# A change to a kernel

A Trainium2 kernel in Tile for eight cores. Each change is traced through the code before it is run; then its result is given, and at the end why.

## The inputs

From the reference program:

~~~python
D_MODEL = 1024
BATCH = 1
SEQ = 1024
DEPTH = 1
N_MIXERS = 2
N_FNET_LAYERS = (DEPTH + N_MIXERS - 1) // N_MIXERS
N_SSD_LAYERS = DEPTH // N_MIXERS
LN_EPS = 1e-5
DEEPNORM_ALPHA = (2.0 * DEPTH) ** 0.25
DEEPNORM_BETA = (8.0 * DEPTH) ** -0.25
FN_WIDTH = D_MODEL
FN_GROUPS = 8
FN_GROUP_DIM = FN_WIDTH // FN_GROUPS
SSM_EXPAND = 2
D_INNER = SSM_EXPAND * D_MODEL
HEAD_DIM = 64
N_SSM_HEADS = D_INNER // HEAD_DIM
SSM_GROUPS = 8
HEADS_PER_GROUP = N_SSM_HEADS // SSM_GROUPS
D_STATE = 128
SSM_CONV = 5
CHUNK = 128
CONV_DIM = D_INNER + 2 * SSM_GROUPS * D_STATE
D_IN_PROJ = D_INNER + CONV_DIM + 2 * N_SSM_HEADS
D_FF = 2816
FF_CONV = 3
kernel_name = "bidir_fnet_ssd_hybrid_deepnorm"
~~~

The reference program's inputs, by name, type and shape, before any split over the cores:

~~~text
x: bfloat16 [1, 1024, 1024]
emb_ln_g: bfloat16 [1024]
emb_ln_b: bfloat16 [1024]
fn_w_in: bfloat16 [1, 1024, 1024]
fn_b_in: bfloat16 [1, 1024]
fn_w_out: bfloat16 [1, 1024, 1024]
fn_b_out: bfloat16 [1, 1024]
ssd_w_in: bfloat16 [0, 1024, 6208]
ssd_conv_w: bfloat16 [0, 5, 4096]
ssd_conv_b: bfloat16 [0, 4096]
ssd_a_log_fwd: bfloat16 [0, 32]
ssd_a_log_bwd: bfloat16 [0, 32]
ssd_dt_bias_fwd: bfloat16 [0, 32]
ssd_dt_bias_bwd: bfloat16 [0, 32]
ssd_d: bfloat16 [0, 32]
ssd_norm_g: bfloat16 [0, 2048]
ssd_w_out: bfloat16 [0, 2048, 1024]
ln_tok_g: bfloat16 [1, 1024]
ln_tok_b: bfloat16 [1, 1024]
ff_w_up: bfloat16 [1, 1024, 5632]
ff_conv_w: bfloat16 [1, 3, 5632]
ff_conv_b: bfloat16 [1, 5632]
ff_w_down: bfloat16 [1, 2816, 1024]
ln_ffn_g: bfloat16 [1, 1024]
ln_ffn_b: bfloat16 [1, 1024]
~~~

## The kernel

This version passes the check below.

~~~python
import math
from contextlib import ExitStack
import numpy as np
import ml_dtypes
import concourse.bass as bass
from concourse import mybir
from concourse.libnrt import PhysicalAddress, get_dma_mask_from_physical, logical_to_physical_core_id
BF = mybir.dt.bfloat16
F32 = mybir.dt.float32
ALU = mybir.AluOpType
ACTF = mybir.ActivationFunctionType
ENG = mybir.EngineType
G = [list(range(8))]
ALPHA = 2.0 ** 0.25
EPS = 1e-5
N = 1024
NS = 129
FS = 352
KP = [128, 128, 96]
KO = [0, 4, 1, 5, 2, 6, 3, 7]
PC = [(0, 1), (1, 2), (2, 4), (4, 6), (6, 8)]
def input_shard_spec():
    return {}
def _tables():
    rows = np.zeros((8, 128), np.int64)
    for t in range(8):
        rows[t, 0:64] = 64 * t + np.arange(64)
        rows[t, 64:128] = 961 - 64 * t + np.arange(64)
    rows[0, 127] = 512
    n = rows.reshape(-1)
    tab = np.zeros((8, N, NS), np.float64)
    rs = np.zeros((8, NS), np.float64)
    for c in range(8):
        k = 64 * c + np.arange(64)
        ph = 2 * np.pi * ((n[:, None] * k[None, :]) % N) / N
        tab[c, :, 0:64] = np.cos(ph)
        tab[c, :, 65:129] = np.sin(ph)
    tab[0, :, 64] = np.where(n % 2 == 0, 1.0, -1.0) - 1.0
    rs[0, 0] = N
    rs[0, 64] = -N
    tab /= 32.0
    rs /= 32.0
    t = tab.reshape(8, 8, 128, NS).transpose(0, 2, 1, 3).reshape(8, 128, 8 * NS)
    r = np.broadcast_to(rs[:, None, :], (8, 128, NS))
    t = np.concatenate([t, r], axis=2).reshape(8 * 128, 9 * NS)
    c = np.arange(128)
    ph = 2 * np.pi * ((c[:, None] * c[None, :]) % 128) / 128
    s = 1 / math.sqrt(128.0)
    ct = np.concatenate([np.cos(ph) * s, np.sin(ph) * s, -np.sin(ph) * s, np.eye(128)], axis=1)
    pm = np.concatenate([0.5 * (c[:, None] % 64 == c[None, :] % 64), 0.25 * (c[:, None] % 32 == c[None, :] % 32)],
                        axis=1).astype(np.float32)
    sel = np.zeros((8, 8, 6 * 128 + NS + 8), np.float64)
    sel[:, 0, 0:128] = 1.0
    sel[:, 1, 128:256] = ALPHA
    sel[:, 3, 128:256] = 1.0
    sel[:, 4, 256:384] = 1.0
    sel[:, 5, 384:512] = ALPHA
    sel[:, 6, 512:640] = 1.0
    sel[:, 7, 640:768] = 1.0
    sel[:, 2, 768:768 + NS] = rs
    sel[:, :, 768 + NS:] = np.eye(8)
    bf = ml_dtypes.bfloat16
    return t.astype(bf), ct.astype(bf), pm, sel.reshape(64, -1).astype(bf)
def kernel(tc, ins, outs):
    nc = tc.nc
    V, S, P, T, SY = nc.vector, nc.scalar, nc.gpsimd, nc.tensor, nc.sync
    x = ins["x"][0]
    w_in = ins["fn_w_in"][0]
    w_out = ins["fn_w_out"][0]
    w_up = ins["ff_w_up"][0]
    w_dn = ins["ff_w_down"][0]
    cw = ins["ff_conv_w"][0]
    cb = ins["ff_conv_b"][0]
    out = outs[0][0]
    t_np, ct_np, pm_np, sel_np = _tables()
    seq_tab = nc.inline_tensor(t_np, name="seq_tab")
    ch_tab = nc.inline_tensor(ct_np, name="ch_tab")
    pm_tab = nc.inline_tensor(pm_np, name="pm_tab")
    sel_tab = nc.inline_tensor(sel_np, name="sel_tab")
    def dep(a, b, why):
        tc.add_manual_dep(a.ins, b.ins.name,
                          mybir.DependencyInfo(mybir.DependencyClass.Sync, mybir.DependencyReason.DATA), reason=why)
    with (
        tc.sbuf_pool(name="sb", bufs=1) as sb,
        tc.sbuf_pool(name="wk", bufs=2) as wk,
        tc.sbuf_pool(name="st", bufs=4) as st,
        tc.manual_schedule(),
        ExitStack() as es,
    ):
        tab = sb.tile([128, 9, NS], BF, name="tab")
        ctab = sb.tile([128, 3, 128], BF, name="ctab")
        idt = sb.tile([128, 128], BF, name="idt")
        pmt = sb.tile([128, 2, 128], F32, name="pmt")
        sel = sb.tile([128, 6 * 128 + NS + 9], BF, name="sel")
        xo = sb.tile([128, 1024], BF, name="xo")
        xt = sb.tile([128, 8, 1024], BF, name="xt")
        tabs = sb.tile([128, 8, NS], BF, name="tabs")
        csb = sb.tile([128, NS], BF, name="csb")
        nones = sb.tile([128, 128], BF, name="nones")
        bfix = sb.tile([128, 8, 2], F32, name="bfix")
        rows8 = sb.tile([128, 1024], BF, name="rows8")
        cwt = sb.tile([4, 2, FS], BF, name="cwt")
        wi = sb.tile([128, 8, 1024], BF, name="wi")
        wo = sb.tile([128, 2, 8, 512], BF, name="wo")
        wu = sb.tile([128, 8, 2, FS], BF, name="wu")
        wd = [xt, sb.tile([128, 8, 1024], BF, name="wd1"), sb.tile([128, 6, 1024], BF, name="wd2")]
        dm = sb.tile([128, 512], BF, name="dm")
        mhalf = sb.tile([128, 1], F32, name="mhalf")
        hown = sb.tile([128, 2, 8, 64], BF, name="hown")
        hA = [sb.tile([128, 8, b - a, 64], BF, name=f"hA{i}") for i, (a, b) in enumerate(PC)]
        hB = [sb.tile([128, 8, 4, 64], BF, name=f"hB{i}") for i in range(2)]
        gsend = [[sb.tile([KP[p], 8, 64], BF, name=f"gs{h}{p}") for p in range(3)] for h in range(2)]
        grecv = [[sb.tile([128, 8, 64], BF, name=f"gr{h}{p}") for p in range(2)] for h in range(2)]
        gr4 = [sb.tile([128, 9, 64], BF, name=f"gr4{h}") for h in range(2)]
        gr5 = [sb.tile([128, 11, 64], BF, name=f"gr5{h}") for h in range(2)]
        yb = [[sb.tile([128, 512], BF, name=f"y{p}{gv}") for gv in range(2)] for p in range(2)]
        y45 = [sb.tile([128, 512], BF, name=f"y{i}") for i in (4, 5)]
        wp = sb.tile([128, 8, 192], BF, name="wp")
        cw45 = sb.tile([128, 2, 4], F32, name="cw45")
        wx5 = sb.tile([128, 1], F32, name="wx5")
        tx5 = sb.tile([128, 1], F32, name="tx5")
        ec = sb.tile([128, 9], F32, name="ec")
        q128 = sb.tile([128, 128], F32, name="q128")
        epst = sb.tile([128, 1], F32, name="epst")
        hl = sb.tile([128, 6], F32, name="hl")
        oA = sb.tile([128, 8, 512], BF, name="oA")
        oB = [sb.tile([128, 8, 256], BF, name=f"oB{i}") for i in range(2)]
        g0bc = sb.tile([128, 1024], BF, name="g0bc")
        g2h = sb.tile([128, 512], BF, name="g2h")
        b2h = sb.tile([128, 512], BF, name="b2h")
        g2q = sb.tile([128, 256], BF, name="g2q")
        b2q = sb.tile([128, 256], BF, name="b2q")
        so = sb.tile([128, 2], F32, name="so")
        stall = sb.tile([128, 8, 2], F32, name="stall")
        V.memset(rows8[:].bitcast(F32), 0.0)
        V.memset(sel[:].bitcast(F32), 0.0)
        V.memset(mhalf[:], -0.5)
        V.memset(ec[:], 0.0)
        V.memset(ec[:, 1::3], EPS / ALPHA ** 2)
        V.memset(epst[:], EPS)
        V.memset(q128[:], 1 / 128)
        def load_pair(m, eng=SY):
            eng.dma_start(out=xt[0:64, 2 * m:2 * m + 2, :],
                          in_=x[128 * m:128 * m + 128, :].rearrange("(a p) d -> p a d", p=64))
            if m == 0:
                eng.dma_start(out=xt[64:128, 1, :], in_=x[897:961, :])
                eng.dma_start(out=xt[64:127, 0, :], in_=x[961:1024, :])
                eng.dma_start(out=xt[127:128, 0, :], in_=x[512:513, :])
            else:
                if m == 3:
                    eng.dma_start(out=idt[:], in_=ch_tab[:, 384:512])
                b = 961 - 64 * (2 * m + 1)
                eng.dma_start(out=xt[64:128, 2 * m:2 * m + 2, :][:, ::-1, :],
                              in_=x[b:b + 128, :].rearrange("(a p) d -> p a d", p=64))
        vecs = ["emb_ln_g", "emb_ln_b", "fn_b_in", "fn_b_out", "ln_tok_g", "ln_tok_b", "ln_ffn_g", "ln_ffn_b"]
        def load_row(i):
            src = ins[vecs[i]][:] if i < 2 else ins[vecs[i]][0]
            P.dma_start(out=rows8[i:i + 1, :], in_=src.rearrange("(a b) -> a b", a=1))
        P.dma_start(out=xt[0:64, 2:4, :], in_=x[128:256, :].rearrange("(a p) d -> p a d", p=64))
        for i in range(8):
            load_row(i)
        P.dma_start(out=xt[64:128, 2:4, :][:, ::-1, :], in_=x[769:897, :].rearrange("(a p) d -> p a d", p=64))
        pid = SY.partition_id()
        pida = S.partition_id()
        SY.dma_start(out=xo[0:64, :], in_=x[bass.ds(pid * 64, 64), :])
        SY.dma_start(out=xo[127:128, :], in_=x[bass.ds(1024 - ((pid + 7) % 8 + 1) * 64, 1), :])
        S.dma_start(out=xo[64:127, :], in_=x[bass.ds(961 - pida * 64, 63), :])
        S.preload_act_table_set("sqrt_and_others")
        load_pair(2)
        S.dma_start(out=tab[:], in_=seq_tab[bass.ds(pida * 128, 128), :].rearrange("p (a b) -> p a b", b=NS))
        S.dma_start(out=sel[0:8, 0:6 * 128 + NS + 8], in_=sel_tab[bass.ds(pida * 8, 8), :])
        S.dma_start(out=cwt[0:3, :, :],
                    in_=cw.rearrange("t (g f) -> t g f", g=2)[:, :, bass.ds(pida * FS, FS)])
        S.dma_start(out=cwt[3:4, :, :],
                    in_=cb.rearrange("(a g f) -> a g f", a=1, g=2)[:, :, bass.ds(pida * FS, FS)])
        for m in (3, 0):
            load_pair(m)
        for k in range(8):
            SY.dma_start(out=wi[:, k, :], in_=w_in[k * 128:(k + 1) * 128, :])
        SY.dma_start(out=ctab[:], in_=ch_tab[:, 0:384].rearrange("p (a b) -> p a b", b=128))
        for q in range(4):
            SY.dma_start(out=wo[:, 0, 2 * q:2 * q + 2, :],
                         in_=w_out[q * 256:(q + 1) * 256, 0:512].rearrange("(k p) f -> p k f", p=128))
        for c in range(2):
            for a, b in ((0, 4), (4, 8)) if c == 0 else ((0, 4), (4, 6), (6, 8)):
                SY.dma_start(out=wo[:, 1, a:b, c * 256:(c + 1) * 256],
                             in_=w_out[a * 128:b * 128, 512 + c * 256:768 + c * 256]
                             .rearrange("(k p) f -> p k f", p=128))
        wup = w_up.rearrange("(k p) (g f) -> p k g f", p=128, g=2)
        for k in range(8):
            SY.dma_start(out=wu[:, k, :, :], in_=wup[:, k, :, bass.ds(pid * FS, FS)])
        g2r, b2r = (ins[n][0:1, :] for n in ("ln_ffn_g", "ln_ffn_b"))
        for m, gd, bd in ((64, g2h, b2h), (32, g2q, b2q)):
            for q in range(128 // m):
                for dst, src in ((gd, g2r), (bd, b2r)):
                    SY.dma_start(out=dst[q * m:q * m + m, :],
                                 in_=src[:, q * 8 * m:(q + 1) * 8 * m].to_broadcast([m, 8 * m]))
        SY.dma_start(out=pmt[:], in_=pm_tab[:, :].rearrange("p (a b) -> p a b", a=2))
        V.memset(csb[:], 0.0)
        V.memset(nones[:], -1.0)
        V.memset(oB[0][:].bitcast(F32), 0.0)
        V.memset(dm[:].bitcast(F32), 0.25)
        ident = idt[:]
        def rstd_of(r, ve):
            P.tensor_tensor(r, ve, mhalf[:], ALU.pow)
        sc = sb.tile([128, 8, 8], F32, name="sc")
        scw = sb.tile([128, 6, 4], F32, name="scw")
        YT = sb.tile([128, 8, NS], BF, name="YT")
        HT = sb.tile([128, 9, NS], BF, name="HT")
        fT = sb.tile([128, 8, 128], BF, name="fT")
        r1 = sb.tile([128, 1024], BF, name="r1")
        xoh = sb.tile([128, 1024], BF, name="xoh")
        xh1 = sb.tile([128, 1024], BF, name="xh1")
        rsf = sb.tile([128, 2], F32, name="rsf")
        so6 = st.tile([128, 2, 6], F32, name="s6")
        for i in range(2):
            V.bn_stats(so6[:, i, :], xo[:, i * 512:(i + 1) * 512])
        mvo = st.tile([128, 2], F32, name="mv")
        V.bn_aggr(mvo[:], so6[:].rearrange("p a b -> p (a b)"))
        veo = st.tile([128, 1], F32, name="ve")
        V.tensor_scalar(veo[:], mvo[:, 1:2], EPS, None, ALU.add)
        sob = so[:].bitcast(BF)
        stb = stall[:].rearrange("p a b -> p (a b)").bitcast(BF).rearrange("p (a b) -> p a b", b=4)
        V.tensor_copy(sob[:, 2:3], mvo[:, 0:1])
        V.tensor_tensor(sob[:, 3:4], mvo[:, 0:1], sob[:, 2:3], ALU.subtract)
        with tc.collective(replica_groups=G, shared_outs=[stall[:]], sems=1) as cc:
            rstd_of(so[:, 0:1], veo[:])
            inc = cc.remote_dma_broadcast_einops(stall[:], so[:], remote_sem=cc.sems[0], repeat="R p f -> S p R f")
            cc.wait_inc(cc.sems[0], inc, acquire=[stall[:]])
        shared = [t[:] for t in hA + hB + grecv[0] + grecv[1] + gr4 + gr5 + [oA] + oB]
        cc = es.enter_context(tc.collective(replica_groups=G, shared_outs=shared, sems=22))
        with tc.psum_pool(name="pa", bufs=1) as pa:
            def bank(tag, dt=F32):
                return pa.tile([128, 512 if dt is F32 else 1024], dt, name="b" + tag, tag=tag)
            def warm(dst, n, rhs=None):
                for _ in range(n):
                    T.matmul(dst, dm[:, 0:128], dm[:] if rhs is None else rhs, start=True, stop=True,
                             skip_group_check=True)
            zw = bank("Z0")
            def yslot(t, j):
                return t[j // 3][:, (j % 3) * NS:(j % 3 + 1) * NS]
            def bview(t, n=3):
                return t[:, 0:n * NS].rearrange("p (a c) -> p a c", c=NS)
            def bcast(tag, l, h):
                z = bank(tag)
                T.matmul(z[:], l, rows8[:, h * 512:(h + 1) * 512], start=True, stop=True)
                return z
            warm(zw[:], 9)
            ps1 = bank("H0")
            for k in range(8):
                T.matmul(ps1[:, k * 2:k * 2 + 2], rows8[:, k * 128:(k + 1) * 128], sel[:, 768 + NS:770 + NS],
                         start=True, stop=True, skip_group_check=True)
            z0 = [bcast(t, sel[:, 0:128], h) for h, t in enumerate(("H1", "H2"))]
            z = [bank("Z0"), bank("Z1")]
            T.matmul(z[0][:], sel[:, 128:256], rows8[:, 0:512], start=True, stop=False)
            T.matmul(z[1][:, 0:256], sel[:, 128:256], rows8[:, 512:768], start=True, stop=False)
            Yp = [bank(f"Y{i}") for i in range(3)]
            cps = bank("H0")
            order = [4, 5, 2, 3, 6, 7, 0, 1]
            for i, s in enumerate(order):
                if i in (2, 5):
                    S.activation(tabs[:, s, :], tab[:, s, :], ACTF.Copy, scale=stall[:, s, 0:1])
                else:
                    V.tensor_scalar(tabs[:, s, :], tab[:, s, :], stall[:, s, 0:1], None, ALU.mult)
            V.tensor_scalar(xoh[:], xo[:], mvo[:, 0:1], so[:, 0:1], ALU.subtract, ALU.mult)
            V.tensor_copy(rsf[:], tab[:, 8, 0:65:64])
            V.tensor_copy(sc[:, :, 0:2], ps1[:, 0:16].rearrange("p (a b) -> p a b", b=2))
            for h in range(2):
                S.copy(g0bc[:, h * 512:(h + 1) * 512], z0[h][:])
                V.scalar_tensor_tensor(r1[:, h * 512:(h + 1) * 512], xoh[:, h * 512:(h + 1) * 512], ALPHA,
                                       g0bc[:, h * 512:(h + 1) * 512], ALU.mult, ALU.mult)
            for i, s in enumerate(order):
                for d in range(8):
                    T.matmul(yslot(Yp, d), xt[:, s, d * 128:(d + 1) * 128], tabs[:, s, :],
                             start=(i == 0 and d % 3 == 0), stop=(i == 7), skip_group_check=True)
                if i == 3:
                    for j, q in enumerate(order):
                        T.matmul(cps[0:2, 0:NS], stb[:, q, 2:4], tabs[:, q, :], start=(j == 0), stop=(j == 7))
                    V.tensor_copy(csb[0:2, :], cps[0:2, 0:NS])
                    V.tensor_tensor(csb[32:34, :], cps[0:2, 0:NS], csb[0:2, :], ALU.subtract)
                if i == 6:
                    for d in range(8):
                        T.matmul(yslot(Yp, d), nones[:], csb[:], start=False, stop=False, skip_group_check=True)
            Hp = [bank(f"H{j}") for j in range(3)]
            for c in range(8):
                T.matmul(yslot(Hp, c)[:, 0:65:64], rows8[:, c * 128:(c + 1) * 128], sel[:, 768:833:64],
                         start=(c % 3 == 0), stop=False, skip_group_check=True)
            for j in range(2):
                V.tensor_scalar(bfix[:, :, j], sc[:, :, 1], rsf[:, j:j + 1], None, ALU.mult)
            def yevac(a, b):
                V.tensor_tensor(YT[:, a:b, :], Yp[a // 3][:, a % 3 * NS:(a % 3 + b - a) * NS]
                                .rearrange("p (a c) -> p a c", c=NS),
                                sc[:, a:b, 0:1].to_broadcast([128, b - a, NS]), ALU.mult)
            def yfix(sl):
                V.tensor_tensor(YT[:, sl, 0:65:64], YT[:, sl, 0:65:64], bfix[:, sl, :], ALU.add)
            for d in (3, 4, 5):
                S.activation(YT[:, d, :], yslot(Yp, d), ACTF.Copy, scale=sc[:, d, 0:1])
            yevac(0, 1)
            yfix(slice(0, 1))
            yevac(1, 3)
            yfix(slice(1, 3))
            yfix(slice(3, 6))
            yevac(6, 8)
            yfix(slice(6, 8))
            for zz, cs in ((z[0][:], slice(0, 512)), (z[1][:, 0:256], slice(512, 768))):
                T.matmul(zz, ident, r1[:, cs], start=False, stop=False)
            for k, c in [(k, c) for k in range(6) for c in range(8)] + \
                    [(k, c) for cs in ((0, 1, 2), (3, 4, 5), (6, 7)) for k in range(6, 8) for c in cs]:
                T.matmul(yslot(Hp, c), wi[:, k, c * 128:(c + 1) * 128], YT[:, k, :],
                         start=False, stop=(k == 7), skip_group_check=True)
            S.copy(HT[:, 0:3, :], bview(Hp[0]))
            V.memset(oB[1][:].bitcast(F32), 0.0)
            V.tensor_copy(HT[:, 3:6, :], bview(Hp[1]))
            S.copy(HT[:, 6:8, :], bview(Hp[2], 2))
            fa, fb, fc = (bank(f"Y{i}") for i in range(3))
            f1 = [fa[:, 0:384].rearrange("p (a b) -> p a b", b=64), fc[:, 0:128].rearrange("p (a b) -> p a b", b=64)]
            f2 = [fb[:, 0:384].rearrange("p (a b) -> p a b", b=64),
                  fc[:, 128:256].rearrange("p (a b) -> p a b", b=64)]
            for i, (a, b) in enumerate(((0, 3), (3, 6), (6, 8))):
                o1 = f1[0][:, a:b, :] if i < 2 else f1[1]
                o2 = f2[0][:, a:b, :] if i < 2 else f2[1]
                st1 = i != 1
                T.matmul(o1, ctab[:, 0, :], HT[:, a:b, 0:64], start=st1, stop=False, skip_group_check=True)
                T.matmul(o1, ctab[:, 2, :], HT[:, a:b, 65:129], start=False, stop=True, skip_group_check=True)
                T.matmul(o2, ctab[:, 0, :], HT[:, a:b, 0:64], start=(i == 0), stop=False, skip_group_check=True)
                T.matmul(o2[:, :, 0], ctab[:, 0, :], HT[:, a:b, 64], start=False, stop=False, skip_group_check=True)
                T.matmul(o2, ctab[:, 1, :], HT[:, a:b, 65:129], start=False, stop=True, skip_group_check=True)
            z.append(bank("H0"))
            T.matmul(z[2][:, 0:256], sel[:, 128:256], rows8[:, 768:1024], start=True, stop=False)
            zc = [(z[0][:], slice(0, 512)), (z[1][:, 0:256], slice(512, 768)), (z[2][:, 0:256], slice(768, 1024))]
            T.matmul(zc[2][0], ident, r1[:, zc[2][1]], start=False, stop=False)
            V.tensor_copy(fT[:, 0:6, 0:64], f1[0])
            S.copy(fT[:, 0:6, 64:128], f2[0][:, :, ::-1])
            V.tensor_copy(fT[:, 6:8, 0:64], f1[1])
            V.tensor_copy(fT[:, 6:8, 64:128], f2[1][:, :, ::-1])
            V.memset(oA[:].bitcast(F32), 0.0)
            s6 = st.tile([128, 3, 6], F32, name="s6z")
            for h, (zz, cs) in enumerate(zc):
                for g in range(8):
                    T.matmul(zz, fT[:, g, :], wo[:, int(h > 0), g, slice(cs.start % 512, (cs.stop - 1) % 512 + 1)],
                             start=False, stop=(g == 7))
                V.bn_stats(s6[:, h, :], zz)
            ps2 = bank("Y1", BF)
            for k in range(8):
                T.transpose(ps2[:, k * 8:k * 8 + 8], rows8[0:8, k * 128:(k + 1) * 128], ident[0:8, 0:8])
            ps3 = ps2[:, 64:128]
            for gv in range(2):
                for p in range(2):
                    j = gv * 2 + p
                    T.transpose(ps3[:, j * 4:j * 4 + 4], cwt[0:4, gv, p * 128:p * 128 + 128], ident[0:4, 0:4])
                o = 64 * (1 - gv)
                T.transpose(ps3[o:o + 64, 16:20], cwt[0:4, gv, 256:320], ident[0:4, 0:4])
            for q in range(4):
                T.transpose(ps3[q * 32:q * 32 + 32, 20:24], cwt[0:4, 1 - q % 2, 320:352], ident[0:4, 0:4])
            warm(bank("Y0")[:], 4)
            mv = st.tile([128, 2], F32, name="mv")
            V.bn_aggr(mv[:], s6[:].rearrange("p a b -> p (a b)"))
            sd = st.tile([128, 1], F32, name="sd")
            S.activation(sd[:], mv[:, 1:2], ACTF.Sqrt, bias=epst[:])
            rs_ = st.tile([128, 1], F32, name="rstd")
            V.reciprocal(rs_[:], sd[:])
            V.tensor_copy(sc[:, :, 4:6], ps2[:, 0:64].rearrange("p (a b) -> p a b", b=8)[:, :, 4:6])
            nm = st.tile([128, 1], F32, name="nm")
            V.scalar_tensor_tensor(nm[:], mv[:, 0:1], -1.0, rs_[:], ALU.mult, ALU.mult)
            def xh(eng, zi, a, b):
                zz, cs = zc[zi][0], slice(zc[zi][1].start + a, zc[zi][1].start + b)
                if eng is S:
                    S.activation(xh1[:, cs], zz[:, a:b], ACTF.Identity, scale=rs_[:], bias=nm[:])
                else:
                    V.tensor_scalar(xh1[:, cs], zz[:, a:b], mv[:, 0:1], rs_[:], ALU.subtract, ALU.mult)
            def turn(eng, s, tag):
                tpt = bank(tag, BF)
                k = KO[s]
                T.transpose(tpt[:, 0:128], xh1[:, k * 128:(k + 1) * 128], ident)
                o = hown[:, :, s, :]
                i_ = tpt[:, 0:128].rearrange("p (a b) -> p a b", b=64)
                if eng is S:
                    S.activation(o, i_, ACTF.Identity, scale=sc[:, k, 4:5], bias=sc[:, k, 5:6])
                else:
                    V.tensor_scalar(o, i_, sc[:, k, 4:5], sc[:, k, 5:6], ALU.mult, ALU.add)
            xh(V, 0, 0, 128)
            xh(S, 1, 0, 128)
            xh(V, 0, 128, 256)
            xh(S, 1, 128, 256)
            turn(V, 0, "H1")
            turn(S, 1, "H2")
            turn(V, 2, "Y2")
            turn(V, 3, "Y0")
            xh(V, 0, 256, 512)
            xh(S, 2, 0, 256)
            turn(V, 4, "Z1")
            turn(S, 5, "H1")
            turn(V, 6, "H2")
            turn(S, 7, "Z0")
            S.preload_act_table_set("silu_and_others")
            V.tensor_copy(scw[:, 0:2].rearrange("p a b -> p (a b)"), ps3[:, 0:8])
            V.tensor_scalar(scw[:, 2:4].rearrange("p a b -> p (a b)"), ps3[:, 8:16], 1 / ALPHA, None, ALU.mult)
            V.tensor_copy(cw45[:].rearrange("p a b -> p (a b)"), ps3[:, 16:24])
            V.tensor_scalar(cw45[0:64, 0, :], cw45[0:64, 0, :], 1 / ALPHA, None, ALU.mult)
            for o in (0, 64):
                V.tensor_scalar(cw45[o:o + 32, 1, :], cw45[o:o + 32, 1, :], 1 / ALPHA, None, ALU.mult)
            V.tensor_copy(wx5[0:64], cw45[0:64, 1, 0:1])
            V.tensor_copy(wx5[64:128], cw45[64:128, 1, 2:3])
            for g in range(2):
                V.tensor_copy(wp[:, :, 64 * g:64 * g + 64], wu[:, :, 1 - g, 256:320])
            for g in range(2):
                V.tensor_copy(wp[:, :, 128 + 32 * g:160 + 32 * g], wu[:, :, 1 - g, 320:352])
        with (
            tc.psum_pool(name="pd", bufs=1, reuse_waits="tile") as pd,
            tc.psum_pool(name="pu", bufs=2, reuse_waits="tile") as pu,
        ):
            loc = cc.sems[21]
            ag = []
            for i, (a, b) in enumerate(PC):
                inc = cc.remote_dma_broadcast_einops(hA[i][:], hown[:, 0, a:b, :], remote_sem=cc.sems[i],
                                                     repeat="R p a f -> S p R a f", local_sem=loc)
                ag.append(cc.last_trigger)
                cc.wait_inc(cc.sems[i], inc, acquire=[hA[i][:]])
            for i in range(2):
                inc = cc.remote_dma_broadcast_einops(hB[i][:], hown[:, 1, 4 * i:4 * i + 4, :],
                                                     remote_sem=cc.sems[5 + i], repeat="R p a f -> S p R a f",
                                                     local_sem=loc)
                ag.append(cc.last_trigger)
                cc.wait_inc(cc.sems[5 + i], inc, acquire=[hB[i][:]])
            wdl = []
            wdr = w_dn.rearrange("(r f) d -> f r d", f=FS)
            parts = [(wd[p][:, r, :], w_dn[r * FS + p * 128:r * FS + p * 128 + 128, :])
                     for p in range(2) for r in range(8)]
            parts += [(wd[2][64 * q:64 * q + 64, j:j + 2, :], wdr[256:320, 2 * j + q:2 * j + q + 3:2, :])
                      for j in (0, 2) for q in range(2)]
            parts += [(wd[2][32 * q:32 * q + 32, 4:6, :], wdr[320:352, q:q + 5:4, :]) for q in range(4)]
            for dst, src in parts:
                    d_ = SY.dma_start(out=dst, in_=src)
                    if len(wdl) < 4:
                        dep(d_, ag[6], "weights behind the gather")
                    else:
                        dep(d_, wdl[-4], "short queue, so that the exchanges do not wait")
                    wdl.append(d_)
            acc = [pd.tile([128, 512], F32, name=f"acc{h}") for h in range(3)]
            pstat = pd.tile([128, 512], F32, name="pstat")
            ups = {}
            def rhs_of(h, k):
                s = KO.index(k)
                if h:
                    return hB[s // 4][:, ::-1, s % 4, :]
                i = [i for i, (a, b) in enumerate(PC) if a <= s < b][0]
                return hA[i][:, :, s - PC[i][0], :]
            def up_main(h, p, gvs=(0, 1)):
                if gvs[0] == 0:
                    ups[h, p] = [pu.tile([128, 512], F32, name=f"up{gv}") for gv in range(2)]
                ks = [(k, gv) for k in KO for gv in gvs]
                if h + p:
                    ks = [(k, gv) for gv in gvs for k in range(8)]
                for j, (k, gv) in enumerate(ks):
                    if h + p == 0 and j == 4:
                        down_init(range(2, 4))
                    T.matmul(ups[h, p][gv][:], wu[:, k, gv, p * 128:p * 128 + 128], rhs_of(h, k),
                             start=(k == 0), stop=(k == 7))
            def up4(h):
                ups[h, 4] = pu.tile([128, 512], F32, name="up0")
                for k in range(8):
                    T.matmul(ups[h, 4][:], wp[:, k, 0:128], rhs_of(h, k), start=(k == 0), stop=(k == 7))
            def up5():
                ups[5] = pu.tile([128, 512], F32, name="up1")
                for k in range(8):
                    for h in range(2):
                        o = 64 * (1 - h)
                        T.matmul(ups[5][o:o + 64, :], wp[:, k, 128:192], rhs_of(h, k), start=(k == 0), stop=(k == 7),
                                 skip_group_check=True)
            def halo():
                for c in range(5):
                    for k in range(8):
                        w = wu[:, k, c % 2, c // 2 * 128:c // 2 * 128 + 128] if c < 4 else wp[:, k, 0:128]
                        T.matmul(pstat[:, 8 + c:9 + c], w, hB[KO.index(k) // 4][:, 0, KO.index(k) % 4, 63:64],
                                 start=False, stop=(k == 7), skip_group_check=True)
            def tap(o, i_, w):
                V.scalar_tensor_tensor(o, i_, w, o, ALU.mult, ALU.add)
            def add(o, i_):
                V.tensor_tensor(o, o, i_, ALU.add)
            def act_taps(h, y, u, w, tag):
                S.activation(y[:], u[:], ACTF.Identity, scale=w[:, 1:2], bias=w[:, 3:4])
                t = wk.tile([128, 512], BF, name="tr" + tag)
                S.activation(t[:, 0:511 - h], u[:, 1:512 - h], ACTF.Copy, scale=w[:, 2:3])
                return t
            def evac(h, p):
                return [act_taps(h, yb[p][gv], ups[h, p][gv], scw[:, gv * 2 + p, :], str(gv)) for gv in range(2)]
            def side_taps(h, y, u, w, c, t):
                w0, w2 = w[:, 0:1], w[:, 2:3]
                e = 512 - h
                tap(y[:, 1:e], u[:, 0:e - 1], w0)
                if h == 0:
                    V.tensor_copy(hl[:, c:c + 1], u[:, 511:512])
                    tap(y[:, 511:512], pstat[:, 8 + c:9 + c], w2)
                else:
                    tap(y[:, 511:512], hl[:, c:c + 1], w0)
                    tap(y[:, 0:1], u[:, 511:512], w0)
                    tap(y[:, 511:512], u[:, 0:1], w2)
                add(y[:, 0:e - 1], t[:, 0:e - 1])
            def product(h, gs, sg, y):
                o = gs if h == 0 else gs[:, ::-1, :]
                V.tensor_tensor(o, sg.rearrange("p (a b) -> p a b", b=64), y.rearrange("p (a b) -> p a b", b=64),
                                ALU.mult)
            def a2a(h, p):
                sem = cc.sems[7 + h * 3 + p]
                gs = gsend[h][p]
                if p < 2:
                    moves = [(grecv[h][p][:], gs[:])]
                else:
                    moves = [(gr4[h][64 * q:64 * q + 64, 1 - q:9 - q, :], gs[0:64]) for q in range(2)]
                    moves += [(gr5[h][32 * q:32 * q + 32, 3 - q:11 - q, :], gs[64:96]) for q in range(4)]
                inc = 0
                for dst, src in moves:
                    inc += cc.remote_dma_broadcast_einops(dst, src, remote_sem=sem,
                                                          rearrange="R p S f -> S p R f", local_sem=loc)
                cc.wait_inc(sem, inc, acquire=[d for d, _ in moves])
            def glu(h, p, t):
                sg = wk.tile([128, 512], BF, name="sg")
                for gv in range(2):
                    side_taps(h, yb[p][gv], ups[h, p][gv], scw[:, gv * 2 + p, :], p * 2 + gv, t[gv])
                    if gv == 0:
                        S.activation(sg[:], yb[p][0][:], ACTF.Silu)
                product(h, gsend[h][p][:], sg[:], yb[p][1][:])
                a2a(h, p)
            def evac4(h):
                return act_taps(h, y45[0], ups[h, 4], cw45[:, 0, :], "0")
            def glu4(h, t, between=None):
                y = y45[0]
                side_taps(h, y, ups[h, 4], cw45[:, 0, :], 4, t)
                sg = wk.tile([128, 512], BF, name="sg")
                S.activation(sg[0:64, :], y[64:128, :], ACTF.Silu)
                r = between() if between else None
                product(h, gsend[h][2][0:64], sg[0:64, :], y[0:64, :])
                return r
            def evac5():
                return act_taps(1, y45[1], ups[5], cw45[:, 1, :], "1")
            def glu5(t):
                y, u, w = y45[1], ups[5], cw45[:, 1, :]
                lo, hi = slice(0, 64), slice(64, 128)
                V.tensor_copy(tx5[lo], u[hi, 511:512])
                V.tensor_copy(tx5[hi], u[lo, 511:512])
                tap(y[:, 1:511], u[:, 0:510], w[:, 0:1])
                tap(y[:, 511:512], tx5[:], wx5[:])
                tap(y[lo, 0:1], u[lo, 511:512], w[lo, 0:1])
                tap(y[hi, 510:511], u[hi, 511:512], w[hi, 2:3])
                tap(y[lo, 511:512], u[lo, 0:1], w[lo, 2:3])
                tap(y[hi, 511:512], u[hi, 510:511], w[hi, 0:1])
                add(y[:, 0:510], t[:, 0:510])
                sg = wk.tile([128, 512], BF, name="sg")
                S.activation(sg[64:96, :], y[96:128, :], ACTF.Silu)
                S.activation(sg[0:32, :], y[32:64, :], ACTF.Silu)
                product(0, gsend[0][2][64:96], sg[64:96, :], y[64:96, :])
                product(1, gsend[1][2][64:96], sg[0:32, :], y[0:32, :])
            G2, B2, OO = [g2h, g2q, g2q], [b2h, b2q, b2q], [oA] + oB
            BT = [(0, 0, 64), (1, 32, 32), (1, 0, 32)]
            def down_init(pairs):
                for j in pairs:
                    for b, (h, o, m) in enumerate(BT):
                        n = m // 16
                        for s in (2 * j, 2 * j + 1):
                            q, kk = divmod(KO[s], n)
                            T.matmul(acc[b][q * m:q * m + m, kk * 128:(kk + 1) * 128], hown[:, h, s, o:o + m], ident,
                                     start=(kk == 0), stop=False, skip_group_check=True)
            def down(b, p, rs=None):
                h, o, m = BT[b]
                w = 8 * m
                for r in rs or range(8 if p < 2 else 6):
                    g = grecv[h][p][:, r] if p < 2 else gr4[h][:, 2 * r + 1] if r < 4 else gr5[h][:, 4 * r - 13]
                    for q in range(128 // m):
                        T.matmul(acc[b][q * m:q * m + m, 0:w], g[:, o:o + m], wd[p][:, r, q * w:(q + 1) * w],
                                 start=False, stop=(p == 2 and r == 5), skip_group_check=True)
            def stats(b):
                w = 8 * BT[b][2]
                s6 = st.tile([128, 6], F32, name="s6f")
                V.bn_stats(s6[:], acc[b][:, 0:w])
                mv_ = st.tile([128, 3], F32, name="mvf")
                V.bn_aggr(mv_[:, 0:2], s6[:])
                V.tensor_scalar(mv_[:, 2:3], mv_[:, 0:1], -1.0, None, ALU.mult)
                V.scalar_tensor_tensor(mv_[:, 1:2], mv_[:, 0:1], mv_[:, 0:1], mv_[:, 1:2], ALU.mult, ALU.add)
                return mv_
            def pair(b, mv_):
                T.matmul(pstat[:, 16 + 3 * b:19 + 3 * b], pmt[:, int(b > 0), :], mv_[:], start=False, stop=True,
                         skip_group_check=True)
            def centre(b):
                w = 8 * BT[b][2]
                ms = st.tile([128, 3], F32, name="ms")
                V.tensor_copy(ms[:], pstat[:, 16 + 3 * b:19 + 3 * b])
                m, e2, nm_ = (ms[:, i:i + 1] for i in range(3))
                sd = st.tile([128, 1], F32, name="sd")
                S.activation(sd[:], m, ACTF.Sqrt, bias=e2, scale=nm_)
                rs_ = st.tile([128, 1], F32, name="rstd")
                o = wk.tile([128, 512], F32, name="o")
                V.scalar_tensor_tensor(o[:, 0:w], acc[b][:, 0:w], m, G2[b][:], ALU.subtract, ALU.mult)
                V.reciprocal(rs_[:], sd[:])
                return o, rs_
            def finish(b, o, rs_, c=None):
                w = 8 * BT[b][2]
                cs = slice(0, w) if c is None else slice(c * w // 2, (c + 1) * w // 2)
                V.scalar_tensor_tensor(OO[b][:, 0, cs], o[:, cs], rs_[:], B2[b][:, cs], ALU.mult, ALU.add)
            def send(b):
                oo = OO[b]
                np_ = 4 if b == 2 else 2
                pw = 128 // np_
                for arm in tc.SwitchCoreId([ENG.Pool], n=128):
                    r = arm.logical % 8
                    dst = logical_to_physical_core_id(arm.logical - r, arm.node_id_4)
                    if r:
                        pa_ = PhysicalAddress.from_phys(dst)
                        for i in range(np_):
                            ps = slice(i * pw, i * pw + pw)
                            cc.remote_dma(oo[ps, r, :], oo[ps, 0, :], remote_sem=cc.sems[13 + 2 * b + i],
                                          pid=pa_.pnc, routing_id=pa_.rid,
                                          dma_engine_mask=get_dma_mask_from_physical(int(arm) % 128, dst))
            def gather(b):
                oo = OO[b]
                np_ = 4 if b == 2 else 2
                pw = 128 // np_
                for arm in tc.SwitchCoreId([ENG.Pool, ENG.SP, ENG.Activation], n=128):
                    if arm.logical % 8 == 0:
                        dst = logical_to_physical_core_id(arm.logical, arm.node_id_4)
                        n = sum(bin(get_dma_mask_from_physical(
                            logical_to_physical_core_id(arm.logical + q, arm.node_id_4), dst)).count("1")
                            for q in range(1, 8))
                        cc.wait_entry_barrier(synchronizes=[oo[:]])
                        for i in range(np_):
                            cc.wait_inc(cc.sems[13 + 2 * b + i], n, acquire=[oo[i * pw:i * pw + pw, :, :]])
                        store(b)
                        if b == 2:
                            store_rows()
            def store(b):
                eng = [SY, S]
                if b == 0:
                    for q in range(2):
                        eng[q].dma_start(out=out[0:512, q * 512:q * 512 + 512].rearrange("(r p) f -> p r f", p=64),
                                         in_=oA[q * 64:q * 64 + 64, :, :])
                    return
                n = 32 if b == 2 else 31
                for q in range(4):
                    cs = slice(q * 256, q * 256 + 256)
                    dv = out[512:1024, cs].rearrange("(r p) f -> p r f", p=64)[:, ::-1, :]
                    o0 = 33 if b == 1 else 1
                    eng[q % 2].dma_start(out=dv[o0:o0 + n], in_=oB[b - 1][q * 32:q * 32 + n, :, :])
            def store_rows():
                ov = oB[0][31::32, :, :]
                P.dma_start(out=out[512:513, :].rearrange("r (q f) -> q r f", q=4), in_=ov[:, 0:1, :])
                P.dma_start(out=out[576::64, :].rearrange("r (q f) -> q r f", q=4)[:, ::-1, :], in_=ov[:, 1:8, :])
            T.matmul(pstat[:, 16:25], q128[:], ec[:], start=True, stop=False, skip_group_check=True)
            down_init(range(2))
            up_main(0, 0)
            t00 = evac(0, 0)
            up_main(0, 1, (0,))
            halo()
            up_main(0, 1, (1,))
            glu(0, 0, t00)
            t01 = evac(0, 1)
            up4(0)
            glu(0, 1, t01)
            t04 = evac4(0)
            up5()
            glu4(0, t04)
            t5 = evac5()
            down(0, 0)
            up_main(1, 0)
            glu5(t5)
            a2a(0, 2)
            t10 = evac(1, 0)
            up_main(1, 1)
            glu(1, 0, t10)
            t11 = evac(1, 1)
            up4(1)
            glu(1, 1, t11)
            t14 = evac4(1)
            down(0, 1)
            down(0, 2)
            glu4(1, t14)
            S.preload_act_table_set("sqrt_and_others")
            a2a(1, 2)
            m0 = stats(0)
            down(1, 0)
            down(1, 1, range(4))
            pair(0, m0)
            down(1, 1, range(4, 8))
            finish(0, *centre(0))
            send(0)
            down(1, 2)
            m1 = stats(1)
            down(2, 0)
            down(2, 1, range(5))
            pair(1, m1)
            down(2, 1, range(5, 8))
            finish(1, *centre(1))
            send(1)
            gather(0)
            down(2, 2)
            m2_ = stats(2)
            pair(2, m2_)
            finish(2, *centre(2))
            send(2)
            gather(1)
            gather(2)
            cc.wait_inc(loc, 23 * nc.gpsimd.remote_dma_broadcast_local_sem_inc,
                        acquire_for_writing=[hown[:]] + [g[:] for g in gsend[0] + gsend[1]], block_collective=True)
~~~

## The check

Each version is built for the chip and then run in the instruction-level simulator with its race detector on. The run must end, and the outputs must be finite and agree with the reference within bounds. A version can fail by a data race, a semaphore race, a deadlock, NaN or inf, wrong values, a read of memory that it has not written, or a refusal by the build. The simulator fills memory that was never written with NaN and refuses most reads of bytes that still belong to an earlier tile. Tile gives a tile its slot at its first write; tiles of one tag take their slots in the order in which the code first writes them, while other ready work may be reordered; a deadlock over slots is found when the kernel is built.

## Change 1, to the kernel above

~~~diff
--- before.py
+++ after.py
@@ -187,15 +187,8 @@
                              in_=w_out[a * 128:b * 128, 512 + c * 256:768 + c * 256]
                              .rearrange("(k p) f -> p k f", p=128))
         wup = w_up.rearrange("(k p) (g f) -> p k g f", p=128, g=2)
-        for k in range(8):
+        for k in KO[:6]:
             SY.dma_start(out=wu[:, k, :, :], in_=wup[:, k, :, bass.ds(pid * FS, FS)])
-        g2r, b2r = (ins[n][0:1, :] for n in ("ln_ffn_g", "ln_ffn_b"))
-        for m, gd, bd in ((64, g2h, b2h), (32, g2q, b2q)):
-            for q in range(128 // m):
-                for dst, src in ((gd, g2r), (bd, b2r)):
-                    SY.dma_start(out=dst[q * m:q * m + m, :],
-                                 in_=src[:, q * 8 * m:(q + 1) * 8 * m].to_broadcast([m, 8 * m]))
-        SY.dma_start(out=pmt[:], in_=pm_tab[:, :].rearrange("p (a b) -> p a b", a=2))
         V.memset(csb[:], 0.0)
         V.memset(nones[:], -1.0)
         V.memset(oB[0][:].bitcast(F32), 0.0)
@@ -236,6 +229,8 @@
                 for _ in range(n):
                     T.matmul(dst, dm[:, 0:128], dm[:] if rhs is None else rhs, start=True, stop=True,
                              skip_group_check=True)
+            for tag in ("Y1", "Z1", "H1", "H2", "Y2", "Z0", "Y0", "H0"):
+                bank(tag)
             zw = bank("Z0")
             def yslot(t, j):
                 return t[j // 3][:, (j % 3) * NS:(j % 3 + 1) * NS]
@@ -358,7 +353,10 @@
             sd = st.tile([128, 1], F32, name="sd")
             S.activation(sd[:], mv[:, 1:2], ACTF.Sqrt, bias=epst[:])
             rs_ = st.tile([128, 1], F32, name="rstd")
+            V.tensor_copy(scw[:, 0:2].rearrange("p a b -> p (a b)"), ps3[:, 0:8])
+            V.tensor_scalar(scw[:, 2:4].rearrange("p a b -> p (a b)"), ps3[:, 8:16], 1 / ALPHA, None, ALU.mult)
             V.reciprocal(rs_[:], sd[:])
+            V.tensor_copy(cw45[:].rearrange("p a b -> p (a b)"), ps3[:, 16:24])
             V.tensor_copy(sc[:, :, 4:6], ps2[:, 0:64].rearrange("p (a b) -> p a b", b=8)[:, :, 4:6])
             nm = st.tile([128, 1], F32, name="nm")
             V.scalar_tensor_tensor(nm[:], mv[:, 0:1], -1.0, rs_[:], ALU.mult, ALU.mult)
@@ -368,12 +366,12 @@
                     S.activation(xh1[:, cs], zz[:, a:b], ACTF.Identity, scale=rs_[:], bias=nm[:])
                 else:
                     V.tensor_scalar(xh1[:, cs], zz[:, a:b], mv[:, 0:1], rs_[:], ALU.subtract, ALU.mult)
-            def turn(eng, s, tag):
-                tpt = bank(tag, BF)
+            def turn(eng, s, tpt, c=0):
                 k = KO[s]
-                T.transpose(tpt[:, 0:128], xh1[:, k * 128:(k + 1) * 128], ident)
+                t = tpt[:, c * 128:c * 128 + 128]
+                T.transpose(t, xh1[:, k * 128:(k + 1) * 128], ident)
                 o = hown[:, :, s, :]
-                i_ = tpt[:, 0:128].rearrange("p (a b) -> p a b", b=64)
+                i_ = t.rearrange("p (a b) -> p a b", b=64)
                 if eng is S:
                     S.activation(o, i_, ACTF.Identity, scale=sc[:, k, 4:5], bias=sc[:, k, 5:6])
                 else:
@@ -382,29 +380,24 @@
             xh(S, 1, 0, 128)
             xh(V, 0, 128, 256)
             xh(S, 1, 128, 256)
-            turn(V, 0, "H1")
-            turn(S, 1, "H2")
-            turn(V, 2, "Y2")
-            turn(V, 3, "Y0")
+            turn(V, 0, bank("H1", BF))
+            turn(S, 1, bank("H2", BF))
+            turn(V, 2, bank("Y2", BF))
+            turn(V, 3, bank("Y0", BF))
+            warm(bank("Y1")[:], 2)
             xh(V, 0, 256, 512)
             xh(S, 2, 0, 256)
-            turn(V, 4, "Z1")
-            turn(S, 5, "H1")
-            turn(V, 6, "H2")
-            turn(S, 7, "Z0")
+            tv, ts = bank("Z0", BF), bank("H0", BF)
+            turn(S, 5, ts)
+            turn(V, 4, tv)
+            turn(S, 7, ts, 1)
+            turn(V, 6, tv, 1)
             S.preload_act_table_set("silu_and_others")
-            V.tensor_copy(scw[:, 0:2].rearrange("p a b -> p (a b)"), ps3[:, 0:8])
-            V.tensor_scalar(scw[:, 2:4].rearrange("p a b -> p (a b)"), ps3[:, 8:16], 1 / ALPHA, None, ALU.mult)
-            V.tensor_copy(cw45[:].rearrange("p a b -> p (a b)"), ps3[:, 16:24])
             V.tensor_scalar(cw45[0:64, 0, :], cw45[0:64, 0, :], 1 / ALPHA, None, ALU.mult)
             for o in (0, 64):
                 V.tensor_scalar(cw45[o:o + 32, 1, :], cw45[o:o + 32, 1, :], 1 / ALPHA, None, ALU.mult)
             V.tensor_copy(wx5[0:64], cw45[0:64, 1, 0:1])
             V.tensor_copy(wx5[64:128], cw45[64:128, 1, 2:3])
-            for g in range(2):
-                V.tensor_copy(wp[:, :, 64 * g:64 * g + 64], wu[:, :, 1 - g, 256:320])
-            for g in range(2):
-                V.tensor_copy(wp[:, :, 128 + 32 * g:160 + 32 * g], wu[:, :, 1 - g, 320:352])
         with (
             tc.psum_pool(name="pd", bufs=1, reuse_waits="tile") as pd,
             tc.psum_pool(name="pu", bufs=2, reuse_waits="tile") as pu,
@@ -422,6 +415,22 @@
                                                      local_sem=loc)
                 ag.append(cc.last_trigger)
                 cc.wait_inc(cc.sems[5 + i], inc, acquire=[hB[i][:]])
+            lates = []
+            for k in KO[6:]:
+                lates.append(SY.dma_start(out=wu[:, k, :, :], in_=wup[:, k, :, bass.ds(pid * FS, FS)]))
+            g2r, b2r = (ins[n][0:1, :] for n in ("ln_ffn_g", "ln_ffn_b"))
+            for m, gd, bd in ((64, g2h, b2h), (32, g2q, b2q)):
+                for q in range(128 // m):
+                    for dst, src in ((gd, g2r), (bd, b2r)):
+                        lates.append(SY.dma_start(out=dst[q * m:q * m + m, :],
+                                                  in_=src[:, q * 8 * m:(q + 1) * 8 * m].to_broadcast([m, 8 * m])))
+            lates.append(SY.dma_start(out=pmt[:], in_=pm_tab[:, :].rearrange("p (a b) -> p a b", a=2)))
+            dep(lates[0], ag[1], "behind the first pieces")
+            dep(lates[2], ag[4], "behind the gather")
+            for g in range(2):
+                V.tensor_copy(wp[:, :, 64 * g:64 * g + 64], wu[:, :, 1 - g, 256:320])
+            for g in range(2):
+                V.tensor_copy(wp[:, :, 128 + 32 * g:160 + 32 * g], wu[:, :, 1 - g, 320:352])
             wdl = []
             wdr = w_dn.rearrange("(r f) d -> f r d", f=FS)
             parts = [(wd[p][:, r, :], w_dn[r * FS + p * 128:r * FS + p * 128 + 128, :])
@@ -453,6 +462,8 @@
                     ks = [(k, gv) for gv in gvs for k in range(8)]
                 for j, (k, gv) in enumerate(ks):
                     if h + p == 0 and j == 4:
+                        down_init(range(2))
+                    if h + p == 0 and j == 8:
                         down_init(range(2, 4))
                     T.matmul(ups[h, p][gv][:], wu[:, k, gv, p * 128:p * 128 + 128], rhs_of(h, k),
                              start=(k == 0), stop=(k == 7))
@@ -644,7 +655,6 @@
                 P.dma_start(out=out[512:513, :].rearrange("r (q f) -> q r f", q=4), in_=ov[:, 0:1, :])
                 P.dma_start(out=out[576::64, :].rearrange("r (q f) -> q r f", q=4)[:, ::-1, :], in_=ov[:, 1:8, :])
             T.matmul(pstat[:, 16:25], q128[:], ec[:], start=True, stop=False, skip_group_check=True)
-            down_init(range(2))
             up_main(0, 0)
             t00 = evac(0, 0)
             up_main(0, 1, (0,))
~~~

### Trace

1. Hunks, in order.
 - H1: `wu` preload shrinks to `for k in KO[:6]`; the loads of `g2h`, `b2h`, `g2q`, `b2q` and `pmt` leave the early SP stream.
 - H2: eight unnamed `bank(tag)` calls open pool `pa`, tags Y1, Z1, H1, H2, Y2, Z0, Y0, H0.
 - H3: `scw` and `cw45` copies out of `ps3` (bank Y1) move up beside `V.reciprocal`.
 - H4: `turn` takes a tile and a column block `c`.
 - H5: turns 0–3 keep their banks; `warm(bank("Y1")[:], 2)` is added; turns 5, 4, 7, 6 share two tiles, tags H0 and Z0; the old `ps3` copies and the `wp` copies leave.
 - H6: `lates` loads `wu` rows for `KO[6:]`, then the gains, biases and `pmt`, with two `dep`s; the `wp` copies follow.
 - H7, H8: `down_init(range(2))` moves from before `up_main(0, 0)` to its j == 4, and `range(2, 4)` from j == 4 to j == 8.

2. H1 with H6: is every byte still loaded? `KO` is [0, 4, 1, 5, 2, 6, 3, 7]. The early rows are 0, 4, 1, 5, 2, 6 and the late rows are 3 and 7, so all eight appear once. The gain loads are 2·2 for m = 64 plus 4·2 for m = 32, which is 12; with `pmt` and two `wu` rows, `lates` has 15 entries. `lates[0]` is row 3, `lates[1]` row 7 and `lates[2]` the first `g2h` piece. Indices 0 and 2 therefore match the two reasons given. `wup` and `pid` are defined earlier. `g2r` and `b2r` are redefined before use, and their only printed users are the moved DMAs.

3. Are the late bytes read before their load in program order? `wu[:, 3]` and `wu[:, 7]` are read by the `wp` copies, which follow the `lates` loop, and by `up_main` and `halo`, later still. `pmt` is read in `pair`, `G2` and `B2` in `centre` and `finish`, all after. Tile derives those read-after-write waits from tile accesses, on each DMA's completion. No read precedes its writer.

4. Can the new `dep`s close a cycle? `dep(d_, ag[6], ...)` in the old code makes the first argument wait for the second, so row 3 waits for `ag[1]` and the first `g2h` load for `ag[4]`. `ag[1]` sends `hown[:, 0, 1:2, :]`, written by `turn(S, 1, ...)`. `ag[4]` sends slots 6 and 7, written by turns 6 and 7. Those need `xh1`, `sc`, `ident` and PSUM tiles, none of which comes from `lates`.
 SP then waits in its stream at `lates[0]`; what sits behind it is the rest of `lates` and the `wd` loads, not an input of the turns. VectorE waits at the first `wp` copy for rows 3 and 7; every vector turn precedes it. The Pool waits between the triggers need pieces from peers, and a peer sends piece i from `hown` alone. The chain runs one way: turns, trigger, `wu` load, `wp`, up projections.

5. H2: do eight tiles with no write block their tags at bufs = 1? A tile gets its slot at its first write. These tiles have none and no name survives the loop, so by that rule none takes a slot, and later tiles of each tag are ordered among their writes. The number of tags is still eight: Z0, Z1, Y0–Y2, H0–H2, eight banks of 2 KiB, exactly PSUM. The printed lines do not show how the builder handles a tile with no access, though the calls plausibly fix the bank order of the tags. This remains an unseen part and carries no finding.

6. H3: are the moved reads after their writers? The `ps3` transposes are issued before `V.bn_aggr`. `scw[:, 0:2]` takes columns 0–7 and `scw[:, 2:4]` columns 8–15, four columns per j for j = 0..3, all 128 partitions. `cw45` takes 16–23: for 16–19, gv 0 writes 64–127 and gv 1 writes 0–63; for 20–23, four quarters of 32. All is written. Each vector instruction has one PSUM input, and its output is SBUF. The later in-place `1 / ALPHA` scalings of `cw45` still follow its copy.

7. Added warm in Y1: does it overwrite a live tile? The tag's previous tile is `ps2`, with its view `ps3`. Its reads are the `scw` copies, the `cw45` copy and the `sc[:, :, 4:6]` copy, all now before the warm. The old copies after turn 7 are removed. Tag Y1 has one slot, so the warm must wait for those vector reads, which depend only on earlier PE work. It writes 512 fp32, one bank, with `dm` on both sides, filled by memset. No PE work that VectorE needs for those reads lies behind the warm. It closes.

8. H4 and H5, the shared tiles. `tv` takes tag Z0, last held by `z[0]`; its final read is `xh(V, 0, 256, 512)`, written before. `ts` takes H0, last held by `z[2]`; its final read is `xh(S, 2, 0, 256)`, also before.
 Slots give k: 5→6, 4→2, 7→7, 6→3. Columns of `xh1`: k = 6, 7 are 768–1023 from the scalar half; k = 2, 3 are 256–511 from the vector half. All exist before the transposes.

9. Is there a bank collision on `ts`? Turn 5 writes columns 0–127 and ScalarE reads them; turn 7 then writes 128–255 of the same bank. The Trainium skill's PSUM page says any two engines on one bank × quadrant collide, disjoint columns included. Here the pair lies in one tile, and Tile orders two engines on one bank within a tensor. So turn 7's transpose waits for ScalarE's read, and turn 6's for VectorE's.
 Could the second transpose damage the first block? The same page says a 2-byte transpose writes aligned words and clears bits, not data. 128 bf16 is an even run; column 128 starts at byte 256. Block 0 survives, and has been read by then.

10. Does the order 5, 4, 7, 6 deadlock? PE order is T0, T1, T2, T3, warm, T5, T4, T7, T6. T5 needs scalar `xh` 2; T7 needs scalar evacuation 5; T4 needs vector `xh` 0; T6 needs vector evacuation 4. VectorE runs 0, 2, 3, `xh`, 4, 6; ScalarE runs 1, `xh`, 5, 7. Every wait points to earlier work.

11. H7 and H8: trips of `up_main(0, 0)`. j = 0, 1 use k = 0 (`hA[0]`), j = 2, 3 use k = 4 (`hA[1]`). At j = 4, `down_init(range(2))` uses slots 0–3; at j = 8, slots 4–7; j = 14, 15 use k = 7. The `acc` matmul order is still pair 0, 1, 2, 3.
 Does a start clear a partial sum? For b = 0 (n = 4) slot 0 gives q 0, kk 0 with start, slot 1 gives k = 4, q 1, kk 0 with start, then slot 2 gives q 0, kk 1 without. For b = 1, slots 0–3 give q 0, 2, 0, 2 with kk 0, 0, 1, 1, and slots 4–7 give q 1, 3, 1, 3. Each start falls in its own quadrants first, and `acc` and `up` are separate banks. Call sites with h + p > 0 skip both branches. `down(0, 0)` comes much later.

12. Pool handover: `pd` has `acc0`–`acc2` and `pstat`, `pu` two tags of two slots: eight banks. Moving `down_init` makes `up0` and `up1` take banks before the `acc` tiles. Their reuse waits point at users of `pa` tiles, all work issued before this block and free of `pd` or `pu`. The `wp` copies use SBUF only, and VectorE reaches them after its last `pa` read. No cycle appears.

13. Semaphores: `loc` expects 23 increments: 7 gathers, four moves for p < 2 and 2·6 for p = 2, which is 23. The change adds no remote send.

14. Weighing: no fault is established. The riskiest new access is the second transpose into `ts` and `tv` beside the other engine's read of the same bank, closed by `t = tpt[:, c * 128:c * 128 + 128]` lying in one tile, which Tile serialises by bank. The next risk is the late `wu` load under the `wp` copies, closed by the tracked write and the acyclic chain through `ag[1]`. What remains open is the builder's handling of the eight unwritten tiles. The forecast is a pass.

Verdict before the run: it passes the check (chance of passing: 82 in 100).

### Result

The version passed the check.

## Why change 1 passed

A near version read memory that it had not written, or went out of bounds:

~~~text
concourse.bass_interp.WorkerFailure: Worker process crashed during simulation: 1 (exit code 1), 2 (exit code 1), 3 (exit code 1), 4 (exit code 1), 5 (exit code 1), 6 (exit code 1), 7 (exit code 1), 8 (exit code 1)
Worker 1 raised RuntimeError: Attempt to read data for sbuf tensor wu_120 (id: 21) accessed memory that's partially uninitialized
(The other workers' errors are in this exception's `raised`, and on stderr.)
~~~

From that version to this one:

~~~diff
--- before.py
+++ after.py
@@ -399,8 +399,4 @@
             V.tensor_copy(wx5[0:64], cw45[0:64, 1, 0:1])
             V.tensor_copy(wx5[64:128], cw45[64:128, 1, 2:3])
-            for g in range(2):
-                V.tensor_copy(wp[:, :, 64 * g:64 * g + 64], wu[:, :, 1 - g, 256:320])
-            for g in range(2):
-                V.tensor_copy(wp[:, :, 128 + 32 * g:160 + 32 * g], wu[:, :, 1 - g, 320:352])
         with (
             tc.psum_pool(name="pd", bufs=1, reuse_waits="tile") as pd,
@@ -432,4 +428,8 @@
             dep(lates[0], ag[1], "behind the first pieces")
             dep(lates[2], ag[4], "behind the gather")
+            for g in range(2):
+                V.tensor_copy(wp[:, :, 64 * g:64 * g + 64], wu[:, :, 1 - g, 256:320])
+            for g in range(2):
+                V.tensor_copy(wp[:, :, 128 + 32 * g:160 + 32 * g], wu[:, :, 1 - g, 320:352])
             wdl = []
             wdr = w_dn.rearrange("(r f) d -> f r d", f=FS)
~~~

The place that could most easily have broken is the read of `wu` by the `wp` copies. `for k in KO[:6]` loads rows 0, 4, 1, 5, 2, 6 early, and rows 3 and 7 arrive only from `for k in KO[6:]` in the `lates` loop. Each copy, such as `V.tensor_copy(wp[:, :, 64 * g:64 * g + 64], wu[:, :, 1 - g, 256:320])`, reads all eight rows.

The near version kept the four copies (two loops of two) after the `wx5` copies, ahead of the pools and of the `lates` loop. Nothing had written rows 3 and 7 there, and Tile cannot make a read wait for a write that the code traces later. Its message, "sbuf tensor wu_120 ... partially uninitialized", fits six written rows out of eight. The message names no instruction, so the reader is likely the first `wp` copy. The only difference between the two versions is the place of these copies.

In this version they follow `dep(lates[2], ag[4], "behind the gather")`. Rows 3 and 7 now have a traced earlier writer, so the copies wait for those DMAs. Row 3 waits for `ag[1]`, whose source `hown` needs nothing from `lates`, so no cycle forms. The deciding rule comes from the code's order, Tile's tracking of tile accesses, and the message.

On a chip. No chip run of this version is shown, and a pass in the simulator leaves that open.

The trace in hindsight. Step 3 decided it: the `wp` copies "follow the `lates` loop", which is exactly what the near version lacked; step 4 adds that the wait closes no cycle.

Step 4 is false in "The Pool waits between the triggers need pieces from peers": here `cc.wait_inc` without `block_collective=True` executes nothing and holds no engine; later accesses of `hA` and `hB` wait. It is also false in "what sits behind it is the rest of `lates` and the `wd` loads": `store` puts output DMAs on `SY` too. Neither changes the outcome.

Step 5 and the end of step 14 left the eight unwritten `bank(tag)` tiles open; the result shows that the build accepts them. Step 14 ranked the `tv`/`ts` transposes above the late `wu` load, whereas the near version failed at the latter.

To carry over. When a change splits a tile's load and moves part of it later, list every read of the whole tile and check that each stands after the last part's load in program order, then that the moved load's own waits do not depend on those reads.
